# A change to a kernel

A Trainium2 kernel in raw Bass. Each change is traced through the code before it is run; then its result is given, and at the end why.

## The inputs

From the reference program:

~~~python
D_MODEL = 1024
BATCH = 1
SEQ = 256
DEPTH = 2
CHUNK = 64
N_MIXERS = 2
MLSTM_HEADS = 4
MLSTM_DK = 128
MLSTM_DV = 256
CONV_W = 4
POOL_WINDOWS = (2, 4, 8, 16)
POOL_GROUPS = 4
POOL_GW = D_MODEL // POOL_GROUPS
MEM_LEN = 256
XATTN_HEADS = 4
XATTN_HD = D_MODEL // XATTN_HEADS
D_FF = 4 * D_MODEL
N_A = (DEPTH + 1) // 2
N_B = DEPTH // 2
ALPHA = (2 * DEPTH) ** 0.25
BETA = (8 * DEPTH) ** -0.25
LN_EPS = 1e-5
DEPTH_2 = 1
N_DIFF_HEADS = 4
DIFF_HEAD_DIM = 64
DIFF_WIDTH = N_DIFF_HEADS * 2 * DIFF_HEAD_DIM
N_MLA_HEADS = 4
MLA_NOPE_DIM = 128
MLA_ROPE_DIM = 64
MLA_QK_DIM = MLA_NOPE_DIM + MLA_ROPE_DIM
MLA_V_DIM = 128
MLA_Q_RANK = 384
MLA_KV_RANK = 256
MLA_WIDTH = N_MLA_HEADS * MLA_V_DIM
MIX_WIDTH = DIFF_WIDTH + MLA_WIDTH
IN_WIDTH = 3 * DIFF_WIDTH + MLA_Q_RANK + MLA_KV_RANK + MLA_ROPE_DIM
IN_SPLITS = [DIFF_WIDTH, 2 * DIFF_WIDTH, 3 * DIFF_WIDTH,
             3 * DIFF_WIDTH + MLA_Q_RANK, 3 * DIFF_WIDTH + MLA_Q_RANK + MLA_KV_RANK]
N_MOD = 6
EPS = 1e-6
def setup_inputs(seed=0):
    out = dict(first_inputs(seed))
    for name, value in second_inputs(seed + 1).items():
        if name != "x":
            out[name + "_2"] = value
    return out
def setup_inputs(seed=0):
    import zlib
    import numpy as np
    out = dict(_drawn_inputs(seed))
    spreads = {}
    factors = {'mlstm_norm_g': 8.0,
     'pool_scale': 8.0,
     'mlp_b1': 6.071,
     'mlp_b2': 3.276,
     'lambda_q1_2': 3.104,
     'g_q_lat_2': 4.933}
    for name, (base, spread) in spreads.items():
        noise = np.random.default_rng([zlib.crc32(name.encode()), seed]).standard_normal(out[name].shape)
        drawn = base * np.exp(spread * noise) if base else spread * noise
        out[name] = __import__('jax').numpy.asarray(drawn.astype(out[name].dtype))
    for name, factor in factors.items():
        out[name] = (out[name] * factor).astype(out[name].dtype)
    return out
~~~

## The kernel

This version passes the check below. Parts that the changes do not touch are left out, as marked.

~~~python
import math
from contextlib import ExitStack
import numpy as np
import concourse.bass as bass
from concourse import mybir
F32 = mybir.dt.float32
F32R = mybir.dt.float32r
ACT = mybir.ActivationFunctionType
ALU = mybir.AluOpType
AX = mybir.AxisListType.X
ALPHA = 4 ** 0.25
LN_EPS = 1e-5
# ... lines 13 to 15 left out
NS = 4
CH = 2048
# ... lines 18 to 20 left out
C_LNG, C_LNB, C_B1, C_NG, C_C = 32, 80, 128, 192, 200
C_GM, C_GF, C_GQ, C_GK, C_GD = 256, 264, 272, 275, 277
class Count:
    known = False
    def __init__(self, sem):
        self.sem, self.at, self.n = sem, {}, 0
    def add(self, key):
        self.n += 1
        assert self.at.setdefault(key, self.n) == self.n, key
        return self.sem
    def __getitem__(self, key):
        assert key in self.at or not Count.known, key
        return self.sem, self.at.get(key, 1)
# ... lines 34 to 36 left out
    def add(self):
        self.n += 1
        return self.sem
# ... lines 40 to 42 left out
    def then_inc(self, sem, by=1):
        return self
# ... lines 45 to 50 left out
    def add(name, src, a, b):
        out.append((name, src, a, b))
# ... lines 53 to 108 left out
def qup_parts(w, raw):
    r = raw[:, 0:1152].rearrange("p (k h c) -> p k h c", k=3, h=2)
    o = w[:, 0:1536].rearrange("p (k c) -> p k c", k=3)
    part = lambda a: o[:, :, a:a + 128].rearrange("p k (h c) -> p k h c", h=2)
    return [(o[:, :, 0:256].rearrange("p k (h c) -> p k h c", h=2), r[:, :, :, 0:128]),
            (part(256), r[:, :, :, 128:192]),
            (part(384)[:, :, :, 0:32], r[:, :, :, 160:192]),
            (part(384)[:, :, :, 32:64], r[:, :, :, 128:160])]
def build_program(nc, I, out):
    ctx = ExitStack()
    with ctx:
        def sb(name, shape, dt=F32):
            return ctx.enter_context(nc.sbuf_tensor(name, shape, dt))
        def sem(name):
            return ctx.enter_context(nc.semaphore(name))
# ... lines 124 to 126 left out
            return counts[-1]
        RAW = [sb(f"raw{i}", [128, CH]) for i in range(NR)]
        WH = [sb(f"wh{i}", [128, CH], F32R) for i in range(NS)]
        WL = [sb(f"wl{i}", [128, CH], F32R) for i in range(NS)]
# ... lines 131 to 138 stand in the diff
        AR = sb("AR", [128, 8800])
        FH = [FHT[:, 512 * i:512 * i + 512] for i in range(2)]
        FL = [FLT[:, 512 * i:512 * i + 512] for i in range(2)]
        BV = [sb(f"bv{i}", [128, 1024]) for i in range(2)]
        IDN = sb("IDN", [128, 128])
        PC = sb("PC", [128, 278])
        SM = sb("SM", [128, 352])
        BN = sb("BN", [128, 2, 16])
        YB = [ctx.enter_context(nc.psum_tensor(f"YB{i}", [128, 512], F32)) for i in range(4)]
        WB = [ctx.enter_context(nc.psum_tensor(f"WB{i}", [128, 512], F32)) for i in range(4)]
# ... lines 149 to 156 left out
        halves = lambda w: w.rearrange("p (f c) -> p f c", f=2)
# ... lines 158 to 161 left out
        V1 = AR[:, 4128:4128 + 2064].rearrange("p (t h c) -> p t h c", t=2, h=4)
        OG = AR[:, 6192:6192 + 2048].rearrange("p (t c) -> p t c", t=2)
        GT = AR[:, 8240:8240 + 256]
        MSK = AR[:, 8544:8800]
# ... lines 166 to 168 left out
        YH, YL = (w[:, 0:1024].rearrange("p (k c) -> p k c", k=4) for w in (FHT, FLT))
        GH = FH[0][:, :].rearrange("p (k c) -> p k c", k=8)
        GL = FL[0][:, :].rearrange("p (k c) -> p k c", k=8)
        DT = [AR[:, 384 * n:384 * n + 384] for n in range(2)]
        SC = [AR[:, 768 + 384 * n:1152 + 384 * n] for n in range(2)]
        JK = AR[:, 1536:1792]
        UC = cols("uc", 72)
        MH = cols("mh", 2)
        CACT = cols("cact", 8)
        CT = [S[:, 2 * n:2 * n + 2, :].rearrange("p k c -> p (k c)") for n in range(2)]
# ... lines 179 to 185 stand in the diff
        MOD = AR[:, 0:6144]
        ONE = TMP[:, 2048:2176]
        MC = cols("mc", 32)
        GB = AR[:, 6144:8192].rearrange("p (n c) -> p n c", n=2)
        Uf = U[:, :, :].rearrange("p t c -> p (t c)")
        Sf = S[:, :, :].rearrange("p k c -> p (k c)")
        DQ = AR[:, 0:1024].rearrange("p (h c) -> p h c", h=4)
        KD = AR[:, 1024:2048].rearrange("p (h c) -> p h c", h=4)
        DV = AR[:, 3072:4096].rearrange("p (t c) -> p t c", t=2)
        QL = AR[:, 4096:4864].rearrange("p (t c) -> p t c", t=2)
        KL = AR[:, 4864:5504].rearrange("p (t c) -> p t c", t=2)
        PTS = [Uf[:, 1536:1920], AR[:, 5504:5888]]
        OTS = [w.rearrange("p (t c) -> p t c", t=2) for w in (AR[:, 5888:6144], BV[1][:, 384:640])]
        E2 = [[Uf[:, 768 * n + 384 * m:768 * n + 384 * m + 384] for m in range(2)] for n in range(2)]
        CS = AR[:, 8192:8704].rearrange("p (n c) -> p n c", n=2)
# ... lines 201 to 213 left out
        LB = BV[1][:, 640:896].rearrange("p (n c) -> p n c", n=4)
        LAM = cols("lam", 4)
        JX = {"mix": [KV[:, 2048:3072], KV[:, 3072:4096]]}
# ... lines 217 to 222 stand in the diff
        M = {chunks[n][0]: m for m, n in enumerate(mms)}
        s_raw = [sem(f"raw_in{i}") for i in range(NR)]
        parts = lambda n: chunks[n][1] if isinstance(chunks[n][1], list) else [chunks[n][1]]
        landed = lambda n: (s_raw[n % NR], 16 * sum(len(parts(i)) for i in range(n % NR, n + 1, NR)))
        ends, freed, bank_of, bv_of = {}, {}, {}, {}
# ... lines 228 to 231 left out
        w_hi, w_lo, w_ada, w_pool = (count(n) for n in "w_hi w_lo w_ada w_pool".split())
        pe_turn, pe_front, pe_mlstm, pe_rows, pe_xa, pe_mlp, pe_pool, pe_mod, pe_mix, pe_ffn = (
            count("pe_" + n) for n in "turn front mlstm rows xa mlp pool mod mix ffn".split())
        act_front, act_mlstm, act_y, act_ln, act_xa, act_mlp, act_pool, act_mod, act_mix, act_ffn = (
            count("act_" + n) for n in "front mlstm y ln xa mlp pool mod mix ffn".split())
        dve_zero, dve_front, dve_mlstm, dve_y, dve_ln, dve_xa, dve_mlp, dve_mod, dve_mix, dve_ffn = (
# ... lines 238 to 241 left out
        def tensor(e):
            used, holder = [0], [None] * 4
            def bank(key):
                i = used[0] % 4
                used[0] += 1
                if holder[i] is not None:
                    e.wait_ge(*freed.get(holder[i], (dve_own, 1)))
                holder[i] = key
                bank_of[key] = WB[i]
                return WB[i]
            def fm(m, a, b, off, o, xh=XH, xl=XL, hi=None, lo=None):
                H, L = WH[m % NS], WL[m % NS]
                at = lambda k: slice(k * b + off, k * b + off + 128)
                e.wait_ge(*w_hi[m])
                for k in range(a):
                    if hi:
                        hi(k)
                    e.matmul(o, H[:, at(k)], xh[:, k, :], start=k == 0, stop=False)
                e.wait_ge(*w_lo[m])
                for k in range(a):
                    e.matmul(o, L[:, at(k)], xh[:, k, :], start=False, stop=False)
                for k in range(a):
                    if lo:
# ... lines 265 to 270 stand in the diff
                H, L = WH[m % NS], WL[m % NS]
                e.wait_ge(*w_hi[m])
                for k in range(a):
                    if hi:
                        hi(k)
                    e.matmul(o, xh[:, k0 + k, tk], pick(H, k), start=start and k == 0, stop=False)
                if amid:
                    amid()
                e.wait_ge(*w_lo[m])
                for k in range(a):
                    e.matmul(o, xh[:, k0 + k, tk], pick(L, k), start=False, stop=False)
                for k in range(a):
                    if lo:
                        lo(k)
                    f = e.matmul(o, xl[:, k0 + k, tk], pick(H, k), start=False, stop=stop and k == a - 1)
# ... lines 286 to 307 left out
            def pair(s, names, cnt, free):
                ms = [M[n] for n in names]
                def part(n, t, w, x, ks, wait=None, start=False, stop=False):
                    for k in ks:
                        if wait:
                            wait(k)
                        f = e.matmul(YB[n][:, 256 * t:256 * t + 256], x[:, k, 128 * t:128 * t + 128],
                                     w[ms[n] % NS][:, 256 * k:256 * k + 256], start=start and k == 0,
                                     stop=stop and k == 7)
                    return f
                def first(n, t):
                    hi = ln_hi(s, t) if n == 0 else None
                    e.wait_ge(*w_hi[ms[n]])
                    part(n, t, WH, XH, range(4), hi, start=True)
                    e.wait_ge(*w_lo[ms[n]])
# ... lines 323 to 332 left out
                for n in range(2):
                    first(n, 1)
                    key = ("pair",) + names[n]
                    part(n, 1, WH, XL, range(8), ln_lo(s, 1) if n == 0 else None, stop=True).then_inc(cnt.add(key))
                    ends[ms[n]] = cnt[key]
            def turn_pair(key, src, ready, cnt):
                W = bank(key)
                e.wait_ge(*ready)
# ... lines 341 to 344 left out
                p.then_inc(cnt.add(key))
            def turn(key, src, ks, cnt):
# ... lines 347 to 349 left out
                f.then_inc(cnt.add(key))
# ... lines 351 to 385 left out
            def panel(name, j, cnt):
                Ws = [bank((name, j, t)) for t in range(2)]
                for kh in range(2):
                    m = M[name, j, kh]
                    for t in range(2):
                        p = tm(m, 4, 512, 0, 512, Ws[t][:, :], t, 4 * kh, kh == 0, kh == 1)
                        if kh == 1:
                            p.then_inc(cnt.add((name, j, t)))
                    if kh == 0:
                        p.then_inc(cnt.add((name, j, "half")))
# ... lines 396 to 474 left out
            def ln_turn(s, t, h):
# ... lines 476 to 478 left out
                else:
                    e.wait_ge(*dve_ln["z", s, t, h])
                    for q in (2 * h, 2 * h + 1):
                        turn(("ln", s, t, q), lambda k: U[:, t, 128 * k:128 * k + 128], (2 * q, 2 * q + 1), pe_turn)
# ... lines 483 to 495 left out
                        e.wait_ge(*dve_ln["lo", s, t, (k0 + k) // n])
                return wait
            rows("wout", 2, [("wout", 2), ("wout", 3)], [y(2), y(3)], False, True, amid=lambda: ln_turn("00", 0, 0))
# ... lines 499 to 516 stand in the diff
                                         KT[:, 2 * h + f, :], start=f == 0, stop=f == 1)
                    p.then_inc(pe_xa.add(("s", i, h)))
                def turned(h):
                    W = bank(("xt", i, h))
                    P = halves(PB[h % 2])
                    e.wait_ge(*dve_xa["p", i, h])
# ... lines 523 to 526 left out
                    p.then_inc(pe_xa.add(("t", i, h)))
                def values(h):
                    W = bank(("xv", i, h))
                    e.wait_ge(*act_xa["pt", i, h])
# ... lines 531 to 535 left out
                    p.then_inc(pe_xa.add(("v", i, h)))
                def x(h):
                    return (XH, XL, 2 * h, lambda t, k: e.wait_ge(*act_xa["o", i, h]),
                            lambda t, k: e.wait_ge(*dve_xa["o", i, h]))
# ... lines 540 to 563 left out
            def mlp(i, s, also=None):
                def x(j):
                    return (halves(FH[j % 2]), halves(FL[j % 2]), 0, lambda t, k: e.wait_ge(*act_mlp["h", i, j]),
                            lambda t, k: e.wait_ge(*dve_mlp["h", i, j]))
# ... lines 568 to 577 stand in the diff
                         free if js[0] == 0 else None)
                pair(s, [("w1", i, 0), ("w1", i, 1)], pe_mlp, lambda n: dve_ln["u", s, 0, n])
                turn_pair(("w1", i, 0), CT[0], act_mlp["ct", i, 0], pe_mlp)
                up(2)
                turn_pair(("w1", i, 1), CT[1], act_mlp["ct", i, 1], pe_mlp)
                down([0])
                for j in range(3, 16):
                    up(j)
# ... lines 586 to 735 left out
            def turn_p(key, h, done):
                W = bank(("pt",) + key)
                e.wait_ge(*dve_mix[done, h])
# ... lines 739 to 800 left out
            for f, n in MIXER:
                if f in steps:
                    steps[f](int(n))
# ... lines 804 to 813 stand in the diff
                    return dve_mix["gated", 1, nb] if t else dve_ffn["u", 0] if nb else act_ffn["g", 0]
                rows("down", js[0], [("down", n) for n in js],
                     [(halves(FH[n % 2]), halves(FL[n % 2]), 0, lambda t, k, n=n: e.wait_ge(*act_ffn["h", n]),
                       lambda t, k, n=n: e.wait_ge(*dve_ffn["h", n])) for n in js], js[0] == 0, js[-1] == 10,
                     free if js[0] == 0 else None)
            pair("ffn", [("gate", 0), ("up", 0)], pe_ffn, lambda n: dve_mix["gated", 0, n])
            up("gate", 1)
            turn_pair(("up", 0), SU[0], dve_ffn["u", 0], pe_ffn)
            up("up", 1)
            down([0])
            for j in range(2, 11):
                up("gate", j)
                up("up", j)
# ... lines 827 to 829 left out
        def scalar(e):
            at, steps_ = [0], Steps(act_own)
            def hi_to(m):
                while at[0] < len(mms) and at[0] <= m:
# ... lines 834 to 839 left out
                    if k >= NS:
                        e.wait_ge(*ends.get(k - NS, (act_own, 1)))
# ... lines 842 to 846 left out
                    f.then_inc(w_hi.add(k))
            def wait_own():
                e.wait_ge(*steps_.now())
            def blocks(key, q, t, n, cnt, wait, H=XH, L=XL):
                e.wait_ge(*wait)
                w = bank_of.get(key, WB[0])[:, 0:128 * n].rearrange("p (k c) -> p k c", k=n)
                e.copy(H[:, 4 * q:4 * q + n, 128 * t:128 * t + 128], w).then_inc(cnt.add(key))
# ... lines 854 to 858 left out
            for j in range(4):
# ... lines 860 to 862 left out
                e.copy(QP[:, 2 * j:2 * j + 2, 3:259], halves(W[:, :])).then_inc(act_front.add(("qp", j)))
                freed["in", j] = act_front["qp", j]
                if j == 0:
                    W = bank_of.get("cols", WB[0])
                    e.wait_ge(*pe_front["cols"])
                    e.copy(PC[:, :], W[:, 0:278]).then_inc(act_front.add("pc"))
# ... lines 869 to 872 left out
                    e.copy(GH[:, :, 32:36], GRAW[:, :, 4:8]).then_inc(act_front.add("gates"))
                if j == 2:
# ... lines 875 to 877 left out
                    e.activation(G[4], G[3], ACT.Ln, bias=1.0).then_inc(act_front.add("ln"))
            e.wait_ge(*dve_front["bM"])
            e.activation(GT[32:36, :], G[2], ACT.Exp, scale=-1.0).then_inc(act_front.add("em"))
            e.activation(CACT, PC[:, C_C:C_C + 8], ACT.Silu).then_inc(act_front.add("cact"))
# ... lines 882 to 906 left out
            for q in range(4):
                if q == 2:
                    e.wait_ge(*dve_front["mem", 1])
                e.copy(XH[:, 2 * q:2 * q + 2, :], S[:, 2 * q:2 * q + 2, :]).then_inc(act_mlstm.add(("mt", q)))
            def keys(j):
# ... lines 912 to 914 left out
                e.copy(KT[:, 2 * j:2 * j + 2, :], halves(W[:, :])).then_inc(act_mlstm.add(("mk", j)))
# ... lines 916 to 930 left out
            def mem_values(j):
                hi_to(M["mv", j, 1] + 3)
                for t in range(2):
                    W = bank_of.get(("mv", j, t), WB[0])
                    e.wait_ge(*pe_mlstm["mv", j, t])
                    e.copy(VM[:, t, 512 * j:512 * j + 512], W[:, :]).then_inc(act_mlstm.add(("mv", j, t)))
# ... lines 937 to 965 left out
            def norm(s, g, b, between, amid=None):
                for t in range(2):
                    tk = slice(128 * t, 128 * t + 128)
                    for q in range(4):
# ... lines 970 to 973 left out
                        for n, k in enumerate((2 * q, 2 * q + 1)):
                            f = e.activation(S[:, k, tk], W[:, 128 * n:128 * n + 128], ACT.Identity,
                                             bias=b(k), scale=g(k))
# ... lines 977 to 979 left out
                        e.copy(XH[:, 2 * q:2 * q + 2, tk], S[:, 2 * q:2 * q + 2, tk]
# ... lines 981 to 985 left out
            def ln(i, j, m):
                s = f"{i}{j}"
                for t in range(2):
                    for h in range(2):
                        W = bank_of.get(("ln", s, t, h), WB[0])
                        e.wait_ge(*pe_turn["ln", s, t, h])
                        e.copy(XH[:, 4 * h:4 * h + 4, 128 * t:128 * t + 128],
# ... lines 993 to 998 stand in the diff
                    e.wait_ge(*{"wq": pe_xa, "w1": pe_mlp}[name[0]][("pair",) + name])
                    e.copy(CT[n], YB[n][:, :]).then_inc(cnt.add(("ct", i, n)))
# ... lines 1001 to 1012 stand in the diff
                    if h > 1:
                        e.wait_ge(*pe_xa["t", i, h - 2])
                    for t in range(2):
                        f = e.activation(PB[h % 2][:, 256 * t:256 * t + 256], W[:, 256 * t:256 * t + 256], ACT.Exp,
                                         bias=w[:, t:t + 1], scale=1 / 16, accum_out=w[:, 2 + t:3 + t])
                    f.then_inc(act_xa.add(("e", i, h)))
                    freed["xs", i, h] = act_xa["e", i, h]
                def turned(h):
                    W = bank_of.get(("xt", i, h), WB[0])
                    e.wait_ge(*pe_xa["t", i, h])
                    if h > 0:
                        e.wait_ge(*pe_xa["v", i, h - 1])
                    e.copy(PT, W[:, :]).then_inc(act_xa.add(("pt", i, h)))
                    freed["xt", i, h] = act_xa["pt", i, h]
                def values(h):
                    W = bank_of.get(("xv", i, h), WB[0])
                    e.wait_ge(*pe_xa["v", i, h])
                    e.copy(XH[:, 2 * h:2 * h + 2, :], halves(W[:, :])).then_inc(act_xa.add(("o", i, h)))
# ... lines 1031 to 1050 left out
                values(3)
                hi_to(M["wo", i, 2] + 3)
            def mlp(i, R0):
                pair_out([("w1", i, 0), ("w1", i, 1)], act_mlp, i)
# ... lines 1055 to 1073 stand in the diff
                    e.wait_ge(*act_mlp["s", i, j])
                    e.copy(FH[j % 2], RS).then_inc(act_mlp.add(("h", i, j)))
                hi_to(M["w2", i, 14] + 3)
            ln(0, 0, M["wout", 3] + 3)
            xattn(0)
            ln(0, 1, M["wo", 0, 3] + 3)
            mlp(0, TMP)
            for t in range(2):
                tk = slice(128 * t, 128 * t + 128)
                for g in range(4):
                    e.wait_ge(*pe_pool[t, g])
                    W = bank_of.get(("pool", g), WB[0])
                    e.copy(S[:, 2 * g:2 * g + 2, tk], halves(W[:, :])[:, :, tk]).then_inc(act_pool.add((t, g)))
# ... lines 1087 to 1095 left out
            def gate_rows(n, h):
                e.wait_ge(*pe_mod["g", n, h])
                e.copy(GB[:, n, 512 * h:512 * h + 512], YB[2 * n + h][:, :]).then_inc(act_mod.add(("g", n, h)))
# ... lines 1099 to 1129 left out
            def dv(kh):
                hi_to(M["dv", kh] + 3)
                if kh == 1:
                    for t in range(2):
                        e.wait_ge(*pe_mix["dv", t])
                        e.copy(DV[:, t, :], YB[t][:, :]).then_inc(act_mix.add(("dv", t)))
# ... lines 1136 to 1147 left out
            def rope_key(_):
                W = bank_of.get("kpe", WB[0])
                e.wait_ge(*pe_mix["kpe"])
                e.copy(KPE, W[:, 0:256]).then_inc(act_mix.add("kpe"))
                freed["kpe"] = act_mix["kpe"]
            def q_up(j):
# ... lines 1154 to 1156 left out
                e.copy(QN[:, 2 * j:2 * j + 2, :], halves(W[:, :])).then_inc(act_mix.add(("qn", j)))
                freed["qup", j, 0] = act_mix["qn", j]
            def kv_up(_):
                hi_to(M["kvup",] + 3)
                for g in range(2):
                    W = bank_of.get(("kup", g), WB[0])
                    e.wait_ge(*pe_mix["kup", g])
                    e.copy(KN[:, 2 * g:2 * g + 2, :], halves(W[:, :])).then_inc(act_mix.add(("kup", g)))
                    freed["kup", g] = act_mix["kup", g]
                e.wait_ge(*dve_mix["ql", 1])
                for t in range(2):
                    W = bank_of.get(("vup", t), WB[0])
                    e.wait_ge(*pe_mix["vup", t])
                    e.copy(V2[:, t, :], W[:, :]).then_inc(act_mix.add(("vup", t)))
# ... lines 1171 to 1179 left out
            def turn_p(key, h, before):
# ... lines 1181 to 1184 left out
                e.copy(PTS[h % 2], W[:, 0:384]).then_inc(act_mix.add(("pt",) + key))
# ... lines 1186 to 1207 left out
            def mla_v(h):
                W = bank_of.get(("mo", h), WB[0])
                e.wait_ge(*pe_mix["mo", h])
                e.copy(XH[:, 4 + h, :], W[:, 0:256]).then_inc(act_mix.add(("mo", h)))
            def merged(b):
# ... lines 1213 to 1215 left out
                e.copy(XH[:, 2 * b:2 * b + 2, :], DQ[:, 2 * b:2 * b + 2, :]).then_inc(act_mix.add(("xd", b)))
# ... lines 1217 to 1234 left out
                ffn_half(1)
                hi_to(M["wout2", 3] + 3)
            ffn_half(0)
# ... lines 1238 to 1249 stand in the diff
                    e.wait_ge(*ends.get(M["down", j - 2], (act_own, 1)))
                e.copy(FH[j % 2], SU[j % 2]).then_inc(act_ffn.add(("h", j)))
            hi_to(M["gate", 0] + 3)
            e.wait_ge(*pe_ffn["pair", "gate", 0])
            e.activation(SG[0], YB[0][:, :], ACT.Silu).then_inc(act_ffn.add(("g", 0)))
            hi_to(M["up", 0] + 3)
            gate(1)
            W = bank_of.get(("up", 0), WB[0])
# ... lines 1258 to 1268 stand in the diff
            for t in range(2):
                for h in range(2):
                    e.wait_ge(*dve_ffn["gated", t, h])
                    rms_half("out", t, h)
                cs = slice(512, 1024)
                e.wait_ge(*dve_ffn["out", t, 1])
                e.dma_start(out[0, 128 * t:128 * t + 128, cs], U[:, t, cs]).then_inc(d_out1, 16)
        def vector(e):
            at, steps_ = [0, 0], Steps(dve_own)
# ... lines 1278 to 1280 left out
            def lo_to(m):
                while at[0] < len(chunks) and at[1] <= m:
                    n = at[0]
                    at[0] += 1
# ... lines 1285 to 1302 left out
                    H, L = WH[m_ % NS], WL[m_ % NS]
                    e.wait_ge(*w_hi[m_])
# ... lines 1305 to 1309 left out
                    f.then_inc(w_lo.add(m_))
# ... lines 1311 to 1419 left out
            def head_c(h):
                for t in range(2):
                    Y, w = YB[(2 * h + t) % 4], cols(("hc", h, t), 4)
# ... lines 1423 to 1427 left out
                    e.wait_ge(*po_mlstm["r", h, t])
                    if h == t == 0:
                        e.wait_ge(*act_front["vo", 3, 1])
# ... lines 1431 to 1436 stand in the diff
            decays(0)
            decays(1)
            mem_lows()
# ... lines 1440 to 1452 left out
            def y_blocks(q):
                for t in range(2):
# ... lines 1455 to 1457 left out
                    for n in range(4):
                        k = 4 * q + n
                        H, L = (XH, XL) if q else (YH, YL)
# ... lines 1461 to 1470 left out
            def evac(s, t, q, g, b):
# ... lines 1472 to 1479 left out
                e.tensor_copy(XH[:, 2 * q:2 * q + 2, tk], S[:, 2 * q:2 * q + 2, tk]).then_inc(dve_ln.add(("hi", s, t, q)))
# ... lines 1481 to 1504 left out
            class Norm:
# ... lines 1506 to 1509 left out
                def head(self, t, h):
# ... lines 1511 to 1516 left out
                    e.bn_stats(BN[:, t, 6 * h:6 * h + 6], U[:, t, cs]).then_inc(steps_.add())
# ... lines 1518 to 1522 left out
                def centre(self, t, h):
                    s, cs = self.s, slice(512 * h, 512 * h + 512)
                    e.wait_ge(*self.g_in)
                    e.scalar_tensor_tensor(U[:, t, cs], U[:, t, cs], BN[:, t, 12:13], BV[self.g][:, cs],
                                           ALU.subtract, ALU.mult).then_inc(dve_ln.add(("c", s, t, h)))
# ... lines 1528 to 1536 left out
                def low(self, t, h):
                    s = self.s
                    W, at_ = bank_of.get(("ln", s, t, h), WB[0]), (slice(None), slice(4 * h, 4 * h + 4),
                                                                  slice(128 * t, 128 * t + 128))
                    e.wait_ge(*act_ln["hi", s, t, h])
                    e.tensor_tensor(XL[at_], W[:, :].rearrange("p (k c) -> p k c", k=4), XH[at_].bitcast(F32),
                                    ALU.subtract).then_inc(dve_ln.add(("lo", s, t, h)))
                    freed["ln", s, t, h] = dve_ln["lo", s, t, h]
# ... lines 1545 to 1566 left out
            def xattn(i):
                def q(h):
                    lo_to(M["wq", i, h] + 3)
                def scores(h):
                    W, w = bank_of.get(("xs", i, h), WB[0]), cols(("xs", i, h), 6)
                    e.wait_ge(*pe_xa["s", i, h])
                    step(e.tensor_reduce(w[:, 0:2], halves(W[:, :]), AX, ALU.max))
                    e.tensor_scalar(w[:, 0:2], w[:, 0:2], -1 / 16, None, ALU.mult).then_inc(dve_xa.add(("max", i, h)))
                    e.wait_ge(*act_xa["e", i, h])
# ... lines 1576 to 1579 left out
                    p.then_inc(dve_xa.add(("p", i, h)))
                def values(h):
                    W = bank_of.get(("xv", i, h), WB[0])
                    e.wait_ge(*act_xa["o", i, h])
                    e.tensor_tensor(XL[:, 2 * h:2 * h + 2, :], halves(W[:, :]),
# ... lines 1585 to 1594 stand in the diff
                scores(3)
                values(1)
                lo_to(M["wo", i, 0] + 3)
                values(2)
                lo_to(M["wo", i, 1] + 3)
# ... lines 1600 to 1616 stand in the diff
                        cs = slice(512 * h, 512 * h + 512)
                        e.wait_ge(*b_in)
                        e.scalar_tensor_tensor(X[:, t, cs], BV[n][:, cs], 1 / ALPHA, X[:, t, cs], ALU.mult, ALU.add
                                               ).then_inc(dve_mlp.add(("b2", i, t, h)))
# ... lines 1621 to 1628 left out
            mlp(0, TMP)
            n02 = Norm(0, 2, "w20", lambda t, h: dve_mlp["b2", 0, t, h])
# ... lines 1631 to 1647 left out
            e.wait_ge(*pe_xa["v", 1, 3])
# ... lines 1649 to 1804 left out
            def merged(b):
                e.wait_ge(*act_mix["xd", b])
                e.tensor_tensor(XL[:, 2 * b:2 * b + 2, :], DQ[:, 2 * b:2 * b + 2, :],
                                XH[:, 2 * b:2 * b + 2, :].bitcast(F32), ALU.subtract).then_inc(dve_mix.add(("xd", b)))
# ... lines 1809 to 1819 left out
            def gated(rows, cnt, n, t, h):
                cs = slice(512 * h, 512 * h + 512)
                e.wait_ge(*pe_rows[rows, t, h])
                step(e.tensor_tensor(U[:, t, cs], YB[2 * t + h][:, :], GB[:, n, cs], ALU.mult))
                e.tensor_tensor(X[:, t, cs], X[:, t, cs], U[:, t, cs], ALU.add).then_inc(cnt.add(("gated", t, h)))
# ... lines 1825 to 1827 left out
            lo_to(M["wout2", 3] + 3)
            def product(j, W):
                n = j % 2
# ... lines 1831 to 1856 stand in the diff
                    gated("down", dve_ffn, 1, t, h)
                e.wait_ge(*po_ln["r", "out", t])
                e.wait_ge(*g_in)
                for h in range(2):
                    cs = slice(512 * h, 512 * h + 512)
                    e.scalar_tensor_tensor(U[:, t, cs], X[:, t, cs], cols(("rms", "out", t), 4)[:, 3:4], BV[gi][:, cs],
                                           ALU.mult, ALU.mult).then_inc(dve_ffn.add(("out", t, h)))
        def gpsimd(e):
# ... lines 1865 to 1883 left out
            e.dma_start(U[:, :, :], I["mem"][0].rearrange("(t p) c -> p t c", p=128)).then_inc(d_mem, 16)
# ... lines 1885 to 1954 left out
        def sync(e):
# ... lines 1956 to 1998 left out
            for t in range(2):
                e.wait_ge(*dve_ffn["out", t, 0])
                e.dma_start(out[0, 128 * t:128 * t + 128, 0:512], U[:, t, 0:512]).then_inc(d_out0, 16)
# ... lines 2002 to 2060 left out
~~~

## The check

Each version is built for the chip and then run in the instruction-level simulator with its race detector on. The run must end, and the outputs must be finite and agree with the reference within bounds. A version can fail by a data race, a semaphore race, a deadlock, NaN or inf, wrong values, a read of memory that it has not written, or a refusal by the build. The simulator fills memory that was never written with NaN and refuses most reads of bytes that still belong to an earlier tile.

## Change 1, to the kernel above

~~~diff
--- before.py
+++ after.py
@@ -131,8 +131,8 @@
         X = sb("X", [128, 2, 1024])
         U = sb("U", [128, 2, 1024])
         S = sb("S", [128, 8, 256])
-        XH = sb("XH", [128, 8, 256], F32R)
-        XL = sb("XL", [128, 8, 256], F32R)
+        XS = sb("XS", [128, 8, 512], F32R)
+        XH, XL = XS[:, :, 0:256], XS[:, :, 256:512]
         KV = sb("KV", [128, 4096])
         FHT = sb("FHT", [128, 1280], F32R)
         FLT = sb("FLT", [128, 1280], F32R)
@@ -179,7 +179,8 @@
         KT = KV[:, 0:2048].rearrange("p (k c) -> p k c", k=8)
         VM = KV[:, 2048:4096].rearrange("p (t c) -> p t c", t=2)
         TMP = AR[:, 6144:8800]
-        QT = [TMP[:, 512 * n:512 * n + 512] for n in range(2)]
+        QT = [TMP[:, 512 * n:512 * n + 512] for n in range(2)] + [U[:, 0, 512 * n:512 * n + 512] for n in range(2)]
+        PART = [U[:, 1, 512 * n:512 * n + 512] for n in range(2)] * 2
         PB = [TMP[:, 1024 + 512 * n:1536 + 512 * n] for n in range(2)]
         PT = TMP[:, 2048:2560]
         WM = TMP[:, 1536:2624]
@@ -217,6 +218,7 @@
         JX["ffn"] = JX["out"] = [AR[:, 0:1024], AR[:, 1024:2048]]
         SG = [AR[:, 1024 * n:1024 * n + 512] for n in range(2)]
         SU = [AR[:, 1024 * n + 512:1024 * n + 1024] for n in range(2)]
+        GS, US = AR[:, 2048:2560], AR[:, 2560:3072]
         chunks = chunk_list(I)
         mms = [n for n, c in enumerate(chunks) if c[0][0] not in ("ada", "pool")]
         N = {c[0]: n for n, c in enumerate(chunks)}
@@ -265,6 +267,17 @@
                         lo(k)
                     f = e.matmul(o, H[:, at(k)], xl[:, k, :], start=False, stop=k == a - 1)
                 return f
+            def wide(m, key):
+                H, L = WH[m % NS], WL[m % NS]
+                for f in range(2):
+                    W, at = bank(key + (f,)), lambda k: slice(256 * k + 128 * f, 256 * k + 128 * f + 128)
+                    e.wait_ge(*w_hi[m])
+                    for k in range(8):
+                        e.matmul(W[:, :], H[:, at(k)], XS[:, k, :], start=k == 0, stop=False)
+                    e.wait_ge(*w_lo[m])
+                    for k in range(8):
+                        p = e.matmul(W[:, 0:256], L[:, at(k)], XH[:, k, :], start=False, stop=k == 7)
+                return p
             def tm(m, a, b, c0, c1, o, t, k0, start, stop, xh=XH, xl=XL, hi=None, lo=None, pick=None, amid=None):
                 tk = slice(128 * t, 128 * t + 128)
                 pick = pick or (lambda w, k: w[:, k * b + c0:k * b + c1])
@@ -499,18 +512,16 @@
             ln_turn("00", 0, 1)
             def xattn(i, s, after):
                 def q(h):
-                    m, W = M["wq", i, h], bank(("xq", i, h))
-                    for f in range(2):
-                        p = fm(m, 8, 256, 128 * f, W[:, 256 * f:256 * f + 256])
-                    p.then_inc(pe_xa.add(("xq", i, h)))
+                    m = M["wq", i, h]
+                    wide(m, ("xq", i, h)).then_inc(pe_xa.add(("xq", i, h)))
                     ends[m] = pe_xa["xq", i, h]
                 def q_turn(h):
                     turn_pair(("xq", i, h), CT[h], act_xa["ct", i, h], pe_xa)
                 def scores(h):
                     W = bank(("xs", i, h))
                     e.wait_ge(*act_mlstm["mv", 1, 1])
-                    e.wait_ge(*act_xa["q", i, h])
-                    Q = halves(QT[h % 2])
+                    e.wait_ge(*(act_xa if h < 2 else dve_xa)["q", i, h])
+                    Q = halves(QT[h])
                     for t in range(2):
                         for f in range(2):
                             p = e.matmul(W[:, 256 * t:256 * t + 256], Q[:, f, 128 * t:128 * t + 128],
@@ -568,10 +579,8 @@
                 def free(t, nb):
                     return act_mlp["ct", i, nb] if t == 0 else dve_ln["u", s, t, nb]
                 def up(j):
-                    m, W = M["w1", i, j], bank(("w1", i, j))
-                    for f in range(2):
-                        p = fm(m, 8, 256, 128 * f, W[:, 256 * f:256 * f + 256])
-                    p.then_inc(pe_mlp.add(("w1", i, j)))
+                    m = M["w1", i, j]
+                    wide(m, ("w1", i, j)).then_inc(pe_mlp.add(("w1", i, j)))
                     ends[m] = pe_mlp["w1", i, j]
                 def down(js):
                     rows(f"w2{i}", js[0], [("w2", i, n) for n in js], [x(n) for n in js], js[0] == 0, js[-1] == 15,
@@ -804,10 +813,8 @@
             rows("wout2", 4, [("wout2", 1), ("wout2", 3)], [xo(1), xo(3)], False, True, amid=lambda: ln_turn("ffn", 0, 0))
             ln_turn("ffn", 0, 1)
             def up(name, j):
-                m, W = M[name, j], bank((name, j))
-                for f in range(2):
-                    p = fm(m, 8, 256, 128 * f, W[:, 256 * f:256 * f + 256])
-                p.then_inc(pe_ffn.add((name, j)))
+                m = M[name, j]
+                wide(m, (name, j)).then_inc(pe_ffn.add((name, j)))
                 ends[m] = pe_ffn[name, j]
             def down(js):
                 def free(t, nb):
@@ -993,6 +1000,11 @@
                                W[:, :].rearrange("p (k c) -> p k c", k=4)).then_inc(act_ln.add(("hi", s, t, h)))
                     if t == 0:
                         hi_to(m)
+            def part(key, o, ready, cnt, done):
+                e.wait_ge(*ready)
+                for f in range(2):
+                    p = e.copy(o[:, 256 * f:256 * f + 256], bank_of.get(key + (f,), WB[0])[:, 256:512])
+                p.then_inc(cnt.add(done))
             def pair_out(names, cnt, i):
                 for n, name in enumerate(names):
                     hi_to(M[name] + 3)
@@ -1001,12 +1013,13 @@
             def xattn(i):
                 def q(h):
                     hi_to(M["wq", i, h] + 3)
-                    W = bank_of.get(("xq", i, h), WB[0])
-                    e.wait_ge(*pe_xa["xq", i, h])
-                    if h > 1:
-                        e.wait_ge(*pe_xa["s", i, h - 2])
-                    e.copy(QT[h % 2], W[:, :]).then_inc(act_xa.add(("q", i, h)))
-                    freed["xq", i, h] = act_xa["q", i, h]
+                    if h < 2:
+                        W = bank_of.get(("xq", i, h), WB[0])
+                        e.wait_ge(*pe_xa["xq", i, h])
+                        e.copy(QT[h], W[:, :]).then_inc(act_xa.add(("q", i, h)))
+                        freed["xq", i, h] = act_xa["q", i, h]
+                    else:
+                        part(("xq", i, h), PART[h], pe_xa["xq", i, h], act_xa, ("part", i, h))
                 def scores(h):
                     W, w = bank_of.get(("xs", i, h), WB[0]), cols(("xs", i, h), 6)
                     e.wait_ge(*dve_xa["max", i, h])
@@ -1055,19 +1068,25 @@
                 for j in range(16):
                     if j > 0:
                         hi_to(M["w1", i, max(j, 2)] + 3)
-                    W, R = bank_of.get(("w1", i, j), WB[0]), R0[:, 0:512]
-                    RS = R0[:, 512 + 512 * (j % 2):1024 + 512 * (j % 2)]
-                    e.wait_ge(*pe_mlp["w1", i, j])
-                    for f in range(2):
-                        c = C_B1 + 32 * i + 2 * j + f
-                        p = e.activation(R[:, 256 * f:256 * f + 256], W[:, 256 * f:256 * f + 256], ACT.Relu,
-                                         bias=PC[:, c:c + 1])
-                    p.then_inc(act_mlp.add(("r", i, j)))
-                    freed["w1", i, j] = act_mlp["r", i, j]
+                    R, RS = R0[:, 0:512], R0[:, 512 + 512 * (j % 2):1024 + 512 * (j % 2)]
+                    if j > 1:
+                        if j > 3:
+                            e.wait_ge(*dve_mlp["sum", i, j - 2])
+                        part(("w1", i, j), PART[j % 2], pe_mlp["w1", i, j], act_mlp, ("part", i, j))
+                        e.wait_ge(*dve_mlp["h", i, j - 2])
+                        e.wait_ge(*dve_mlp["sum", i, j])
+                        e.activation(RS, R, ACT.Relu).then_inc(act_mlp.add(("r", i, j)))
+                    else:
+                        W = bank_of.get(("w1", i, j), WB[0])
+                        e.wait_ge(*pe_mlp["w1", i, j])
+                        for f in range(2):
+                            c = C_B1 + 32 * i + 2 * j + f
+                            p = e.activation(RS[:, 256 * f:256 * f + 256], W[:, 256 * f:256 * f + 256], ACT.Relu,
+                                             bias=PC[:, c:c + 1])
+                        p.then_inc(act_mlp.add(("r", i, j)))
+                        freed["w1", i, j] = act_mlp["r", i, j]
                     e.wait_ge(*act_mlp["r", i, j])
-                    if j > 1:
-                        e.wait_ge(*dve_mlp["h", i, j - 2])
-                    e.activation(RS, R, ACT.Square).then_inc(act_mlp.add(("s", i, j)))
+                    e.activation(RS, RS, ACT.Square).then_inc(act_mlp.add(("s", i, j)))
                     if j > 1:
                         hi_to(M["w2", i, j - 2] + 3)
                         e.wait_ge(*ends.get(M["w2", i, j - 2], (act_own, 1)))
@@ -1238,12 +1257,17 @@
             norm("ffn", lambda k: MC[:, 24 + k:25 + k], lambda k: MC[:, 16 + k:17 + k], ffn_between)
             def gate(j):
                 hi_to(M["gate", j] + 3)
-                W = bank_of.get(("gate", j), WB[0])
-                e.wait_ge(*pe_ffn["gate", j])
+                if j > 1:
+                    e.wait_ge(*dve_ffn["gate", j - 1])
+                part(("gate", j), PART[0], pe_ffn["gate", j], act_ffn, ("part", "gate", j))
+                e.wait_ge(*dve_ffn["gate", j])
                 if j > 1:
                     e.wait_ge(*dve_ffn["u", j - 2])
-                e.activation(SG[j % 2], W[:, :], ACT.Silu).then_inc(act_ffn.add(("g", j)))
-                freed["gate", j] = act_ffn["g", j]
+                e.activation(SG[j % 2], GS, ACT.Silu).then_inc(act_ffn.add(("g", j)))
+            def up_part(j):
+                if j > 1:
+                    e.wait_ge(*dve_ffn["up", j - 1])
+                part(("up", j), PART[1], pe_ffn["up", j], act_ffn, ("part", "up", j))
             def high(j):
                 e.wait_ge(*dve_ffn["u", j])
                 if j > 1:
@@ -1258,11 +1282,13 @@
             e.wait_ge(*pe_ffn["up", 0])
             e.copy(FH[0], W[:, :]).then_inc(act_ffn.add(("h", 0)))
             hi_to(M["up", 1] + 3)
+            up_part(1)
             high(1)
             hi_to(M["down", 0] + 3)
             for j in range(2, 11):
                 gate(j)
                 hi_to(M["up", j] + 3)
+                up_part(j)
                 high(j)
                 if j < 10:
                     hi_to(M["down", j - 1] + 3)
@@ -1431,6 +1457,17 @@
                     e.scalar_tensor_tensor(U[:, t, 256 * h:256 * h + 256], Y[:, 0:256], w[:, 3:4],
                                            OG[:, t, 256 * h:256 * h + 256], ALU.mult, ALU.mult
                                            ).then_inc(dve_y.add(("u", h, t)))
+            def join(key, o, part, ready, cnt, done, bias=None):
+                e.wait_ge(*ready)
+                for f in range(2):
+                    W, fs = bank_of.get(key + (f,), WB[0]), slice(256 * f, 256 * f + 256)
+                    if bias:
+                        p = e.scalar_tensor_tensor(o[:, fs], W[:, 0:256], bias(f), part[:, fs], ALU.add, ALU.add)
+                    else:
+                        p = e.tensor_tensor(o[:, fs], W[:, 0:256], part[:, fs], ALU.add)
+                p.then_inc(cnt.add(done))
+                for f in range(2):
+                    freed[key + (f,)] = cnt[done]
             def head_a(h):
                 decays(h)
                 weighted(h)
@@ -1585,10 +1622,14 @@
                                     XH[:, 2 * h:2 * h + 2, :].bitcast(F32), ALU.subtract
                                     ).then_inc(dve_xa.add(("o", i, h)))
                     freed["xv", i, h] = dve_xa["o", i, h]
+                def query(h):
+                    join(("xq", i, h), QT[h], PART[h], act_xa["part", i, h], dve_xa, ("q", i, h))
                 for h in range(3):
                     q(h)
+                query(2)
                 scores(0)
                 q(3)
+                query(3)
                 scores(1)
                 scores(2)
                 values(0)
@@ -1600,17 +1641,26 @@
                 values(3)
                 lo_to(M["wo", i, 2] + 3)
             def mlp(i, R0, late=None):
+                def low(j):
+                    RS = R0[:, 512 + 512 * (j % 2):1024 + 512 * (j % 2)]
+                    e.wait_ge(*act_mlp["h", i, j])
+                    e.tensor_tensor(FL[j % 2], RS, FH[j % 2].bitcast(F32), ALU.subtract
+                                    ).then_inc(dve_mlp.add(("h", i, j)))
+                def hidden(j):
+                    c = C_B1 + 32 * i + 2 * j
+                    if j > 2:
+                        e.wait_ge(*act_mlp["r", i, j - 1])
+                    join(("w1", i, j), R0[:, 0:512], PART[j % 2], act_mlp["part", i, j], dve_mlp, ("sum", i, j),
+                         lambda f: PC[:, c + f:c + f + 1])
                 for n in range(2):
                     lo_to(M["w1", i, n] + 3)
                 for j in range(16):
                     if j > 0:
                         lo_to(M["w1", i, max(j, 2)] + 3)
                     if j > 1:
+                        hidden(j)
                         lo_to(M["w2", i, j - 2] + 3)
-                    RS = R0[:, 512 + 512 * (j % 2):1024 + 512 * (j % 2)]
-                    e.wait_ge(*act_mlp["h", i, j])
-                    e.tensor_tensor(FL[j % 2], RS, FH[j % 2].bitcast(F32), ALU.subtract
-                                    ).then_inc(dve_mlp.add(("h", i, j)))
+                    low(j)
                     if 4 <= j < 8:
                         n, b_in = bv_of.get(("b2", i), (0, (d_bv[0], 16)))
                         t, h = divmod(j - 4, 2)
@@ -1831,26 +1881,28 @@
                 e.wait_ge(*act_ffn["g", j])
                 if j > 1:
                     e.wait_ge(*act_ffn["h", j - 2])
-                e.tensor_tensor(SU[n], W[:, :], SG[n], ALU.mult).then_inc(dve_ffn.add(("u", j)))
+                e.tensor_tensor(SU[n], W, SG[n], ALU.mult).then_inc(dve_ffn.add(("u", j)))
             def low_h(j, src):
                 e.wait_ge(*act_ffn["h", j])
                 e.tensor_tensor(FL[j % 2], src, FH[j % 2].bitcast(F32), ALU.subtract).then_inc(dve_ffn.add(("h", j)))
             lo_to(M["up", 0] + 3)
             e.wait_ge(*pe_ffn["pair", "up", 0])
-            product(0, YB[1])
+            product(0, YB[1][:, :])
             lo_to(M["gate", 1] + 3)
             low_h(0, bank_of.get(("up", 0), WB[0])[:, :])
             freed["up", 0] = dve_ffn["h", 0]
             for j in range(1, 11):
                 if j > 1:
                     lo_to(M["gate", j] + 3)
+                    e.wait_ge(*act_ffn["g", j - 1])
+                join(("gate", j), GS, PART[0], act_ffn["part", "gate", j], dve_ffn, ("gate", j))
                 lo_to(M["up", j] + 3)
-                e.wait_ge(*pe_ffn["up", j])
-                product(j, bank_of.get(("up", j), WB[0]))
-                freed["up", j] = dve_ffn["u", j]
-                low_h(j, SU[j % 2])
+                join(("up", j), US, PART[1], act_ffn["part", "up", j], dve_ffn, ("up", j))
+                e.wait_ge(*dve_ffn["up", j])
+                product(j, US)
                 if j < 10:
                     lo_to(M["down", j - 1] + 3)
+                low_h(j, SU[j % 2])
             gi, g_in = bv_of.get("final", (0, (d_bv[0], 16)))
             for t in range(2):
                 for h in range(2):
~~~

### Trace

1. Hunks in order.
   - XH and XL become the two halves of one F32R tensor XS [128, 8, 512], the same bytes in total.
   - QT grows from two slots to four, the new ones in U[:, 0]. PART is two slots in U[:, 1].
   - GS and US are AR[:, 2048:3072].
   - `wide` is new on the tensor queue. It takes two WB banks per product, under `key + (f,)`.
   - xattn `q`, mlp `up` and ffn `up` call `wide`. `scores` waits on dve_xa for h >= 2.
   - The scalar queue gains `part`. `q`, the mlp loop, `gate` and `up_part` use it.
   - The vector queue gains `join`, used in `query`, `hidden` and the ffn loop.
   - In mlp, RS is now written by Relu and squared in place.
   - `product` takes an AP, and ffn `low_h` moves behind `lo_to(M["down", j - 1] + 3)`.

2. Arithmetic of `wide`. Per f, eight matmuls of H against XS[:, k, :] write 512 fp32 columns, exactly one 2 KiB bank. Columns 0:256 hold H·XH and 256:512 hold H·XL. Eight L·XH products are then added to 0:256. `start=k == 0` clears the bank's bits once, and the later matmuls accumulate on written columns. Adding both halves gives the old three-term sum. Does the first pass read XL too early? `pair` runs first and waits `ln_lo` before its last products, so the lows have landed for the later wides on the same queue.

3. Engine legality. `part` reads PSUM columns 256:512 and writes SBUF. `join` has one PSUM input, W[:, 0:256], and one SBUF input, plus a PC column when biased. The Trainium skill's PSUM page allows VectorE one tensor input from PSUM, so this is within the rule.

4. Could `part` and `join` meet in one bank? `join` begins `e.wait_ge(*ready)`, with ready being the part's increment, so ScalarE has left both banks. Both keys are freed by the join's increment, and `bank` waits on that before PE reuses them. No collision here.

5. Attention. DVE runs q(0), q(1), q(2), query(2), scores(0), q(3), query(3). query(2) needs `act_xa["part", i, 2]`, which needs `pe_xa["xq", i, 2]`. QT[2] and QT[3] are each written once per layer, and `scores` waits on dve_xa for them. The calling order of the tensor and scalar bodies is in left-out lines, so the printed lines show no cycle and do not fully exclude one.

6. mlp, j = 2. ACT: part(2) waits on pe w1 2, then ACT waits on `dve_mlp["h", i, 0]` and `dve_mlp["sum", i, 2]`. DVE: low(0), low(1), then hidden(2), which needs only part 2. ACT has already issued h 0 and h 1 in trips 0 and 1. No cycle.
   j = 7: hidden(7) waits for r 6, so R has been read. part(7) waits for sum 5, so PART[1] has been read. RS for slot 1 waits for h 5.
   j = 15 follows the same pattern. PE's up(j) takes banks whose earlier holders are released by sums already issued. The in-place Square follows a wait on r j. This part is ordered.

7. ffn start, scalar queue, in printed order: `e.activation(SG[0], YB[0][:, :], ACT.Silu)` increments g 0; `hi_to(M["up", 0] + 3)`; `gate(1)`; `W = bank_of.get(("up", 0), WB[0])`; `e.wait_ge(*pe_ffn["up", 0])`; `e.copy(FH[0], W[:, :]).then_inc(act_ffn.add(("h", 0)))`.
   The new gate(1) runs `hi_to(M["gate", 1] + 3)` and then part("gate", 1) after pe gate 1. It then runs the unconditional `e.wait_ge(*dve_ffn["gate", j])` with j = 1. Only after that come Silu into SG[1], and h 0.

8. Who raises `dve_ffn["gate", 1]`, and what precedes it? Vector queue: product(0) waits for act g 0 and increments u 0 (count 1). Then comes `lo_to(M["gate", 1] + 3)`. Then comes `low_h(0, ...)`, whose first line is `e.wait_ge(*act_ffn["h", j])` with j = 0; it increments h 0 (count 2). Only then does the loop begin at j = 1 with `join(("gate", j), GS, PART[0], ...)`, which increments gate 1 (count 3).
   So join gate 1 sits behind the wait for act h 0, while act h 0 sits behind the wait for dve gate 1.

9. Can another increment open either wait? The scalar wait asks dve_ffn for 3. Before join only u 0 and h 0 exist, and h 0 is itself blocked, so the count stands at 1. The vector wait asks act_ffn for h 0, behind g 0, part gate 1 and g 1: it needs 4 and stands at 2 after g 0 and part gate 1. Neither queue can skip its wait. Before the change, gate(1) waited only on PE and read its bank directly, so this cycle is new.

10. Remaining places. Would later trips be consistent? At j = 2, ACT's high(1) waits for u 1, which DVE raises before low_h(1), and gate 2 is joined after that. ACT has issued h 1 before gate(2), so only the peeled j = 0 piece inverts the order. GS and US in AR[:, 2048:3072] lie clear of SG, SU and the `out` junk area in AR[:, 0:2048].

11. Forecast. Steps 7 to 9 give a two-queue cycle, certain on every schedule, with no branch around it. Attention and mlp run before it and show no fault in the printed lines. The run should stop at the start of the ffn, with ScalarE waiting for dve gate 1 and VectorE waiting for act h 0.

Verdict before the run: it deadlocks (chance of passing: 3 in 100).

### Result

The version deadlocked.

~~~text
DeadlockException: Deadlock detected!
simulate(): machine quiescent with 17 timeline(s) still parked — deadlock:
  core 0 I-1858: parked on SemWait { wait: SyncWait { sync_type: semaphore, id: 152, ant_name: Some("dve_ffn"), wait_mode: sem_ge_imm, wait_value: Some(3), wait_reg: None }, receive_overhead_ns: 8 }
  core 0 I-3611: parked on SemWait { wait: SyncWait { sync_type: semaphore, id: 142, ant_name: Some("act_ffn"), wait_mode: sem_ge_imm, wait_value: Some(4), wait_reg: None }, receive_overhead_ns: 7 }
  core 0 I-388: parked on SemWait { wait: SyncWait { sync_type: semaphore, id: 120, ant_name: Some("w_lo"), wait_mode: sem_ge_imm, wait_value: Some(127), wait_reg: None }, receive_overhead_ns: 0 }
[cut]
~~~

## Trying a fix

Steps 7 to 9 already found this fault. The `dve_ffn` wait for 3 is `("gate", 1)`, and the `act_ffn` wait for 4 is `("h", 0)`, behind g 0, part gate 1 and g 1. The message names no engines and is cut; its `w_lo` wait for 127 likely only follows.

~~~diff
--- before.py
+++ after.py
@@ -1278,8 +1278,8 @@
             e.activation(SG[0], YB[0][:, :], ACT.Silu).then_inc(act_ffn.add(("g", 0)))
             hi_to(M["up", 0] + 3)
-            gate(1)
             W = bank_of.get(("up", 0), WB[0])
             e.wait_ge(*pe_ffn["up", 0])
             e.copy(FH[0], W[:, :]).then_inc(act_ffn.add(("h", 0)))
+            gate(1)
             hi_to(M["up", 1] + 3)
             up_part(1)
~~~

`("h", 0)` becomes `act_ffn` 2 and needs only the turn of up 0, which PE issues after gate 1. VectorE then passes `low_h(0, ...)` and joins gate 1 before ScalarE needs it. `lo_to(M["gate", 1] + 3)` may wait for the moved `hi_to`, which does not wait on h 0. The main risk is a later race or wrong value that the deadlock hid; traced banks and slots look ordered. Chance of passing: 85 in 100.

The patched version passed the check.

The run confirms that the cycle is gone, with outputs in bounds; the patched version was not run on a chip. The patch cures the fault and gives up the old order: part gate 1 now waits behind the turn of up 0 and the copy for h 0. "joins gate 1 before ScalarE needs it" is too strong, since `join` first waits for that part. What the try says of `hi_to` and `lo_to` rests on left-out lines: the chunk order and parts of both bodies.

## Why change 1 failed

The rule comes from the code: each queue executes its own waits in order, so two increments that each stand behind a wait for the other can never come. Before the change `gate(1)` had, after its `hi_to`, only a wait for PE and read its bank directly, so its place ahead of the copy for h 0 was harmless.

The same two waits would hang a chip (not run); the Trainium skill's page on hangs lists an unsatisfiable set of semaphore waits as a cause.

The trace in hindsight. The forecast was right. Steps 7 to 9 decided it, and they hold.

One clause of step 6 is too broad: `up(3)` and `up(4)` in the mlp also take the banks of ("w1", i, 0) and ("w1", i, 1), which are freed by act_mlp r 0 and r 1 and not by sums.

Step 5 left the calling order in attention open. The stop at the ffn, and the pass of the patched version with the same attention and mlp hunks, settle that doubt for the simulator. That pass also supports step 10, that only the peeled j = 0 piece inverts the order.

To carry over. When a change makes one engine's queue wait for a new product of another engine, write out both queues with semaphore counts, peeled iterations included, and check that the new producer does not stand, directly or through another queue, behind a wait for something the consumer issues only after its new wait.
